# A change to a kernel

A Trainium2 kernel in raw Bass. Each change is traced through the code before it is run; then its result is given, and at the end why.

## The inputs

From the reference program:

~~~python
D_MODEL = 1024
BATCH = 1
SEQ = 1024
DEPTH = 1
HEAD_DIM = 64
BLOCK = 128
NEG_INF = -1e30
A_HEADS = 8
A_KV_HEADS = 2
A_WINDOW = 128
B_HEADS = 8
B_PATTERNS = ((128, 1), (512, 4), (2048, 16))
C_HEADS = 8
IDX_HEADS = 4
IDX_DIM = 64
TOPK_MAX = 256
D_HEADS = 8
N_BRANCH = 4
BRANCH_WIDTH = 8 * HEAD_DIM
N_ALIBI_HEADS = A_HEADS + B_HEADS + C_HEADS
D_FF = 2816
CONV_WIDTH = 3
LN_EPS = 1e-5
DEEPNORM_ALPHA = (2 * DEPTH) ** 0.25
DEEPNORM_BETA = (8 * DEPTH) ** -0.25
IN_SPLIT_SIZES = (
    A_HEADS * HEAD_DIM, A_KV_HEADS * HEAD_DIM, A_KV_HEADS * HEAD_DIM,
    B_HEADS * HEAD_DIM, B_HEADS * HEAD_DIM, B_HEADS * HEAD_DIM,
    C_HEADS * HEAD_DIM, HEAD_DIM, HEAD_DIM, IDX_HEADS * IDX_DIM, IDX_DIM, IDX_HEADS,
    D_HEADS * HEAD_DIM, D_HEADS * HEAD_DIM, D_HEADS * HEAD_DIM, D_HEADS,
)
IN_WIDTH = sum(IN_SPLIT_SIZES)
kernel_name = "hybrid_gated_parallel_mixer_deepnorm"
_drawn_inputs = setup_inputs
def setup_inputs(seed: int = 0) -> dict:
    key = jax.random.key(seed)
    ks = jax.random.split(key, 17)
    nrm = lambda k, shape, scale: jax.random.normal(k, shape, jnp.float32) * scale
    return {
        "x": nrm(ks[0], (BATCH, SEQ, D_MODEL), 1.0),
        "w_in": nrm(ks[1], (DEPTH, D_MODEL, IN_WIDTH), D_MODEL ** -0.5),
        "b_forget": jnp.linspace(1.0, 6.0, D_HEADS, dtype=jnp.float32)[None] + nrm(ks[2], (DEPTH, D_HEADS), 0.1),
        "sinks": nrm(ks[3], (DEPTH, A_HEADS), 0.5),
        "w_branch": nrm(ks[4], (DEPTH, N_BRANCH, BRANCH_WIDTH, D_MODEL), BRANCH_WIDTH ** -0.5),
        "w_gate": nrm(ks[5], (DEPTH, D_MODEL, N_BRANCH * D_MODEL), D_MODEL ** -0.5),
        "b_gate": nrm(ks[6], (DEPTH, N_BRANCH * D_MODEL), 0.1),
        "w_out": nrm(ks[7], (DEPTH, D_MODEL, D_MODEL), DEEPNORM_BETA * D_MODEL ** -0.5),
        "ln1_g": 1.0 + nrm(ks[8], (DEPTH, D_MODEL), 0.02),
        "ln1_b": nrm(ks[9], (DEPTH, D_MODEL), 0.02),
        "w_up": nrm(ks[10], (DEPTH, D_MODEL, D_FF), D_MODEL ** -0.5),
        "w_ffn_gate": nrm(ks[11], (DEPTH, D_MODEL, D_FF), D_MODEL ** -0.5),
        "conv_w": nrm(ks[12], (DEPTH, CONV_WIDTH, D_FF), CONV_WIDTH ** -0.5),
        "conv_b": nrm(ks[13], (DEPTH, D_FF), 0.02),
        "w_down": nrm(ks[14], (DEPTH, D_FF, D_MODEL), DEEPNORM_BETA * D_FF ** -0.5),
        "ln2_g": 1.0 + nrm(ks[15], (DEPTH, D_MODEL), 0.02),
        "ln2_b": nrm(ks[16], (DEPTH, D_MODEL), 0.02),
    }
def setup_inputs(seed=0):
    import zlib
    import numpy as np
    out = dict(_drawn_inputs(seed))
    spreads = {}
    factors = {'sinks': 6.62,
     'b_gate': 7.101,
     'ln1_g': 2.854,
     'ln1_b': 2.708,
     'conv_b': 8.0,
     'ln2_g': 2.863,
     'ln2_b': 2.858}
    for name, (base, spread) in spreads.items():
        noise = np.random.default_rng([zlib.crc32(name.encode()), seed]).standard_normal(out[name].shape)
        drawn = base * np.exp(spread * noise) if base else spread * noise
        out[name] = jnp.asarray(drawn.astype(out[name].dtype))
    for name, factor in factors.items():
        out[name] = (out[name] * factor).astype(out[name].dtype)
    return out
~~~

## The kernel

This version passes the check below. Parts that the changes do not touch are left out, as marked.

~~~python
import math
from contextlib import ExitStack
import numpy as np
import concourse.bass as bass
from concourse import mybir
F32 = mybir.dt.float32
F32R = mybir.dt.float32r
BF16 = mybir.dt.bfloat16
U32 = mybir.dt.uint32
U8 = mybir.dt.uint8
ALU = mybir.AluOpType
ACT = mybir.ActivationFunctionType
P = 128
D_MODEL = 1024
SEQ = 1024
NTOK = SEQ // P
NKT = D_MODEL // P
HALF = 512
HD = 64
HEADS = 8
BRANCH_WIDTH = HEADS * HD
IDX_HEADS = 4
TOPK = 256
D_FF = 2816
NFF = D_FF // P
NCONV = 3
H_SLOTS = 8
# ... lines 28 to 30 left out
A, B, C, D = range(4)
# ... lines 32 to 38 left out
SLOPES = {A: SLOPE[0::3], B: SLOPE[1::3], C: SLOPE[2::3]}
SCALE = HD ** -0.5
IW_ROW = HD + HEADS
DIST0 = SEQ - P
FIRST_TOPK = TOPK // P
# ... lines 44 to 49 left out
PT_SLOTS = 3
# ... lines 51 to 61 left out
    def next(self, k=1):
        self.n += k
        return self.n
# ... lines 65 to 87 left out
BANK_OF = [sorted(set(_banks), key=_banks.index).index(g) for g in _banks]
# ... lines 89 to 91 left out
    return br in (B, D) or (br, pr) == (A, 0)
# ... lines 93 to 109 left out
    elif br in (B, D):
# ... lines 111 to 127 left out
    if br in (B, D):
        return g == 1 or (pr < PAIRS - 1 and g in (7, 18))
    return g == 3 and (br, pr) != (C, 0)
def topk_at(br, g):
    return {B: (4, 5, 7, 8, 9, 12, 16, 18, 20), A: (1, 3, 8)}.get(br, ()).count(g)
def steps():
    out = [("x",), ("ik_f_iw",), ("iq", 0), ("iq", 1), ("iw",), ("scores",)]
    for nb, br in enumerate(BRANCH_ORDER):
        if br == C:
# ... lines 137 to 144 stand in the diff
        out += [("v_c",)] if br == C else [("v", br, 0)]
        out += [("attn", br, pr) for pr in range(PAIRS)]
        out += [("osplit", br), ("merge", br, nb == 0)]
    out += [("outproj",), ("up",), ("down",)]
# ... lines 149 to 155 left out
def build_layer(nc, x, w_in, b_forget, sinks, w_branch, w_gate, b_gate, w_out, ln1_g, ln1_b,
# ... lines 157 to 159 left out
    def sem(name):
        return ctx.enter_context(nc.semaphore(name))
    def sb(name, shape, dt=F32, scope=ctx):
        return scope.enter_context(nc.sbuf_tensor(name, shape, dt))
    with ctx:
        act_hi = sb("act_hi", [P, NKT, SEQ], F32R)
        act_lo = sb("act_lo", [P, NKT, SEQ], F32R)
# ... lines 167 to 171 left out
        gate_bias = sb("gate_bias", [P, 4 * NKT])
        convw = sb("convw", [P, NCONV, NFF])
        convb = sb("convb", [P, NFF])
# ... lines 175 to 177 left out
        heads = sb("heads", [P, 8, SEQ], F32R, mixer)
        o_t = sb("o_t", [P, 4, SEQ], F32, mixer)
        score = sb("score", [P, SC_COLS], F32, mixer)
        prob = sb("prob", [P, 3, SEQ], F32, mixer)
        pt_hi = sb("pt_hi", [P, PT_SLOTS, HALF], F32R, mixer)
        pt_lo = sb("pt_lo", [P, PT_SLOTS, HALF], F32R, mixer)
# ... lines 184 to 187 left out
        ident_b = sb("ident_b", [P, P], BF16, mixer)
        causal_b = sb("causal_b", [P, P], BF16, mixer)
        causal_neg = sb("causal_neg", [P, P], F32, mixer)
        iw_t = sb("iw_t", [P, NTOK, IDX_HEADS], F32, mixer)
        forget = sb("forget", [P, 1], F32, mixer)
# ... lines 193 to 198 stand in the diff
        gelu_s = sb("gelu_s", [P, SEQ], F32, ffn)
        ffn.close()
        projection = ExitStack()
        wo_late = sb("wo_late", [P, 2, 4, D_MODEL], F32R, projection)
        wo_early = sb("wo_early", [P, 2, 4, D_MODEL], F32R, projection)
# ... lines 204 to 206 left out
        pair = [ctx.enter_context(nc.psum_tensor(f"pair{k}", [P, 1024], F32)) for k in range(2)]
        chunk2 = ctx.enter_context(nc.psum_tensor("chunk2", [P, 1024], F32))
        obank2 = ctx.enter_context(nc.psum_tensor("obank2", [P, 1024], F32))
        chunk = [chunk2[:, 0:HALF], chunk2[:, HALF:1024]]
        obank = [obank2[:, 0:HALF], obank2[:, HALF:1024]]
        c_dram = nc.dram_tensor("c_forget", [HEADS, SEQ], F32, kind="Internal").ap()
        x_loaded = [sem(f"x_loaded{t}") for t in range(NTOK)]
        params_loaded = sem("params_loaded")
        late_params = sem("late_params")
        ident_ready = sem("ident_ready")
        consts_ready = sem("consts_ready")
        raw_loaded = [sem(f"raw_loaded{k}") for k in range(2)]
        hi_ready = sem("hi_ready")
        lo_ready = sem("lo_ready")
        down_used = sem("down_used")
        pair_full = [sem(f"pair_full{k}") for k in range(2)]
        pair_free = [sem(f"pair_free{k}") for k in range(2)]
        q_placed = sem("q_placed")
# ... lines 225 to 230 stand in the diff
        obank_free = sem("obank_free")
        act_part = sem("act_part")
        vec_step = sem("vec_step")
        act_step = sem("act_step")
        pool_step = sem("pool_step")
        exp_done = sem("exp_done")
        rsum_ready = sem("rsum_ready")
        prob_ready = sem("prob_ready")
        pv_used = sem("pv_used")
        vec_part = sem("vec_part")
        c_ready = sem("c_ready")
        c_stored = sem("c_stored")
        c_bias = [sem(f"c_bias{k}") for k in range(2)]
        bias_used = sem("bias_used")
        split_done = sem("split_done")
        ln_loaded = sem("ln_loaded")
        out_ready = sem("out_ready")
        scaled = sem("scaled")
        out_shifted = sem("out_shifted")
        out_stored = sem("out_stored")
        block = ctx.enter_context(nc.Block())
        junk = {where: free.bitcast(U8).rearrange("p (s x) -> p s x", s=2) for where, free in
                (("merge", o_top[:, :]), (B, mid[:, 6, 0:HALF]), (A, prob[:, 0, HALF:SEQ]))}
        v_view = heads[:, 6:8, :].rearrange("p s x -> p (s x)").rearrange(
            "p (t h c) -> p t h c", h=2, c=P)
# ... lines 256 to 261 stand in the diff
        ring_list = []
        split_order = []
        tile_released = []
        def ln_stat(t):
# ... lines 266 to 284 left out
        def half_cols(h):
            return slice(h * HALF, (h + 1) * HALF)
# ... lines 287 to 295 left out
        def w_tile(src, c0, cols, kt=NKT):
# ... lines 297 to 340 left out
        for step in STEPS:
# ... lines 342 to 350 left out
        def split_into(part, g):
            kt, cols, k_out = ring_list[g]
            return (w_hi, w_lo)[part][:, split_index[g] % 2, 0:kt * cols] if k_out is None else wo_tile(part, k_out)
        @block.tensor
        def _(pe):
            ring, chunks, obanks, pvs = Tally(), Tally(), Tally(), Tally()
            tiles, halves, splits, probs = (Tally(), Tally()), Tally(), Tally(), Tally()
# ... lines 358 to 364 stand in the diff
                u = chunks.next() - 1
                if u >= 2:
                    pe.wait_ge(chunk_free, u - 1)
                return chunk[u % 2]
            def weights(kt, cols):
                g = ring.next() - 1
                pe.wait_ge(hi_ready, g + 1)
                pe.wait_ge(lo_ready, g + 1)
                n = split_index[g]
                return ring_view(w_hi, n, kt, cols), ring_view(w_lo, n, kt, cols)
# ... lines 375 to 377 left out
            def project_parts(tile, x_hi, x_lo, kt=NKT, cols=P, arriving=False):
                hi, lo = weights(kt, cols)
                dst = next_pair(tile)
                use = tiles[tile].n
                for s in range(0, SEQ, HALF):
                    for k in range(kt):
                        if arriving and s == 0:
                            pe.wait_ge(split_done, splits.next())
                        for n, (w, a) in enumerate(((hi, x_hi), (hi, x_lo), (lo, x_hi))):
                            last = nc.tensor.matmul(dst[0:cols, s:s + HALF], w[:, k, :], a[:, k, s:s + HALF],
                                                    start=(k == 0 and n == 0), stop=(k == kt - 1 and n == 2))
                        if k % 2 == 1 and (s == 0 or k < kt - 1):
                            yield
                last.then_inc(pair_full[tile], 1)
                tile_released.append((pair_full[tile], use))
            def project_halves():
                hi, lo = weights(NKT, P)
                for s in (0, HALF):
# ... lines 396 to 398 left out
                    for k in range(NKT):
                        for n, (w, a) in enumerate(((hi, act_hi), (hi, act_lo), (lo, act_hi))):
                            last = nc.tensor.matmul(pair[1][:, s:s + HALF], w[:, k, :], a[:, k, s:s + HALF],
                                                    start=(k == 0 and n == 0), stop=(k == NKT - 1 and n == 2))
                        if k == NKT - 1:
                            last.then_inc(half_full, 1)
# ... lines 405 to 410 stand in the diff
                        between(1)
                    t = next_chunk()
                    for j in range(4):
                        last = nc.tensor.transpose(t[:, j * P:(j + 1) * P],
                                                   src[:, (4 * c + j) * P:(4 * c + j + 1) * P], ident[:])
                    last.then_inc(chunk_full, 1)
            def stacked_scores(tile, q, k_hi, k_lo, n, mask_at=None, at=0, beside=0):
                dst = next_pair(tile, beside)[:, at:SEQ]
                for s, m in pieces(n):
                    masked = mask_at is not None and s <= mask_at < s + m
                    nc.tensor.matmul(dst[:, s:s + m], q, k_hi[:, s:s + m], start=True, stop=False)
                    last = nc.tensor.matmul(dst[:, s:s + m], q, k_lo[:, s:s + m], start=False, stop=not masked)
                    if masked:
                        last = nc.tensor.matmul(dst[:, mask_at:mask_at + P], ident_b[:], causal_b[:],
                                                start=False, stop=True)
                last.then_inc(pair_full[tile], 1)
            def scores(br, pr, u):
                h, e, i, k0, n = units_of(br, pr)[u]
                kv = {A: h // 4, C: 0}.get(br, e)
                stacked_scores(0, heads[:, e, i * P:(i + 1) * P],
                               heads[:, 2 + 2 * kv, k0 * P:k0 * P + n], heads[:, 3 + 2 * kv, k0 * P:k0 * P + n],
                               n, i * P if br == D else None, score_at(br, u), scores_beside(br, pr, u))
            def attention(br, pr, filler):
# ... lines 434 to 436 left out
                def transposes(j, c):
# ... lines 438 to 441 left out
                    for kb, halves in group_chunks(br, j)[c]:
                        for w in halves:
                            s = (kb - units[2 * j + w][3]) * P
                            last = nc.tensor.transpose(t[:, at:at + P], prob_slot(br, 2 * j + w)[:, s:s + P], ident[:])
                            at += P
                    last.then_inc(chunk_full, 1)
                def values(j, c):
# ... lines 449 to 455 left out
                    slot = (pvs.next() - 1) % PT_SLOTS
                    pe.wait_ge(chunk_free, chunk_base[j] + c + 1)
                    at = 0
                    for b, (kb, halves) in enumerate(chunks_of[c]):
# ... lines 460 to 463 left out
                        for w, part in enumerate((pt_hi, pt_lo)):
                            last = nc.tensor.matmul(obank[BANK_OF[j] % 2][:, q0:q0 + width], v,
# ... lines 466 to 469 left out
                    if c < len(chunks_of) - 1 or not BANK_EDGE[j][1]:
                        last.then_inc(pv_used, 1)
                    else:
                        last.then_inc(obank_full, 1)
                def fill(parts):
                    for _ in range(parts):
                        next(filler, None)
                chunk_base = chunk_bases(br, pr, chunks.n)
                if (br, pr) == (C, 0):
                    fill(2)
                    scores(br, pr, 0)
                    scores(br, pr, 1)
                if pr == 0:
                    scores(br, pr, 2)
# ... lines 484 to 493 stand in the diff
                    fill(2)
                for g in range(len(stream) + 2):
                    j, c = stream[g] if g < len(stream) else (NGROUPS, 1)
                    for p, u in asked(br, pr, g):
# ... lines 498 to 505 left out
                    if g == 2:
                        pe.wait_ge(chunk_free, chunk_base[1])
# ... lines 508 to 524 left out
            for at, step in enumerate(STEPS):
                kind = step[0]
                if kind == "x":
                    first = []
                    for t in range(NTOK):
                        pe.wait_ge(x_loaded[t], 16)
                        for c in range(2):
                            dst = next_chunk()
                            for j in range(4):
                                k = 4 * c + j
                                last = nc.tensor.transpose(dst[:, j * P:(j + 1) * P],
                                                           mid[:, t, k * P:(k + 1) * P], ident[:])
                            last.then_inc(chunk_full, 1)
                        if t == NTOK // 2 - 1:
                            pe.wait_ge(chunk_free, chunks.n)
# ... lines 540 to 543 left out
                    pe.wait_ge(chunk_free, chunks.n)
                    for tile in first:
                        for _part in tile:
                            pass
                    early.update((at + 1, at + 2))
# ... lines 549 to 556 stand in the diff
                        next(tile)
                    scores(step[1], step[2], 0)
                    next(tile)
                    next(tile)
                    scores(step[1], step[2], 1)
                    for _part in tile:
                        pass
                elif kind == "kv_c":
                    project(1, act_hi, act_lo)
                elif kind == "iw":
                    pe.wait_ge(pair_free[0], tiles[0].n - 1)
                    transpose_tokens(staged)
                elif kind == "v_c":
# ... lines 570 to 583 stand in the diff
                    for dt in range(1, NKT):
                        project(gate_tile(dt), act_hi, act_lo)
                        if step[1] == D and dt >= 4:
                            skip_wo_tile()
                        project(branch_tile(dt - 1), o_hi, o_lo, kt=O_TILES, arriving=dt == 1)
                    project(branch_tile(NKT - 1), o_hi, o_lo, kt=O_TILES)
                elif kind == "outproj":
                    for _k in range(4, NKT):
                        skip_wo_tile()
                    def transpose_x1(t):
                        pe.wait_ge(split_done, merged + NKT + t + 1)
                        for c in range(2):
                            dst = next_chunk()
                            for j in range(4):
                                k = 4 * c + j
                                last = nc.tensor.transpose(dst[:, j * P:(j + 1) * P],
                                                           mid[:, t, k * P:(k + 1) * P], ident[:])
                            last.then_inc(chunk_full, 1)
                    merged = splits.n
                    for t in range(NTOK):
                        dst = next_pair((t + 1) % 2)
                        for k in range(NKT):
# ... lines 606 to 609 left out
                            for m, (a, w) in enumerate(((act_hi, 0), (act_hi, 1), (act_lo, 0))):
                                for s in (0, HALF):
                                    last = nc.tensor.matmul(dst[:, s:s + HALF], a[:, k, t * P:(t + 1) * P],
# ... lines 613 to 632 left out
                elif kind == "down":
                    banks = [pair[1], pair[0], chunk2, obank2]
                    for half in range(2):
# ... lines 636 to 640 left out
                        for t, k in order:
# ... lines 642 to 654 left out
                            hi, lo = rows[k]
                            slot = (half * NFF + k) % H_SLOTS
                            for s in (0, HALF):
                                for m, (l, r) in enumerate(((h_hi, hi), (h_hi, lo), (h_lo, hi))):
                                    last = nc.tensor.matmul(banks[t][:, s:s + HALF],
# ... lines 660 to 672 left out
        def _(sp):
            ring = Tally()
            def load_weights(source):
                dram, kt, cols, _k = source
                g = ring.next() - 1
                if g >= 2:
                    sp.wait_ge(lo_ready, g - 1)
# ... lines 680 to 685 left out
            for t in range(NTOK):
# ... lines 687 to 689 left out
                sp.dma_start(mid[:, t, :], x[0, t * P:(t + 1) * P, :]).then_inc(x_loaded[t], 16)
            def forget_bias(h):
                if h == 0:
                    sp.wait_ge(c_stored, 16)
                sp.wait_ge(bias_used, h + 1)
                sp.dma_start((bias, dist)[h % 2][:, :], c_dram[h].partition_broadcast(P)
                             ).then_inc(c_bias[h % 2], 16)
            for step in STEPS[3:]:
                late = step[0] == "attn" and step[1] == D and 0 < step[2] < PAIRS - 1
                for n, source in enumerate(ring_sources(step)):
# ... lines 700 to 705 stand in the diff
                if step[0] == "attn" and step[1] == D:
                    if step[2] < PAIRS - 1:
                        forget_bias(2 * step[2] + 2)
                    else:
                        forget_bias(2 * step[2] + 1)
                if step[0] == "outproj":
                    for t in range(NTOK):
                        sp.wait_ge(split_done, O_SPLITS + t + 1)
                        sp.dma_start(mid[:, t, :], x[0, t * P:(t + 1) * P, :]).then_inc(x_loaded[t], 16)
            for t in range(NTOK):
                if 4 <= t < NTOK - 1:
                    sp.wait_ge(out_shifted, t - 3)
                else:
                    sp.wait_ge(out_ready, min(t + 1, 5))
                sp.dma_start(out[0, t * P:(t + 1) * P, :], mid[:, t, :]).then_inc(out_stored, 16)
            sp.wait_ge(out_stored, 16 * NTOK)
        @block.scalar
        def _(act):
            ring, chunks, obanks, pts, vparts = Tally(), Tally(), Tally(), Tally(), Tally()
            tiles, halves, staged_at = (Tally(), Tally()), Tally(), {}
# ... lines 726 to 737 left out
            def ahead():
                if ring.n < len(ring_list):
                    split_weights()
# ... lines 741 to 743 left out
            def pair_in(k):
                act.wait_ge(pair_full[k], tiles[k].next())
                return pair[k]
# ... lines 747 to 753 left out
            def part(dst, src, func=ACT.Copy, **kw):
                nc.scalar.activation(dst, src, func, **kw).then_inc(act_part, 1)
# ... lines 756 to 780 left out
            def q_hi(br, pr, e, src, cols=slice(0, SEQ)):
                part(heads[0:HD, e, cols], src, scale=q_scale(br, 2 * pr + e))
            def k_hi(e, src, rows=(0, 1), cols=slice(0, SEQ)):
                for r in rows:
                    part(heads[r * HD:(r + 1) * HD, 2 + 2 * e, cols], src)
# ... lines 786 to 859 left out
            for step in STEPS:
                kind = step[0]
                if kind == "x":
                    for t in range(NTOK):
                        if t == 3:
                            split_weights(2)
                        for c in range(2):
                            src = chunk_in()
                            part(act_hi[:, 4 * c:4 * c + 4, t * P:(t + 1) * P],
                                 src.rearrange("p (k t) -> p k t", k=4))
# ... lines 870 to 894 stand in the diff
                        act.wait_ge(vec_part, vparts.next())
                        nc.scalar.activation(prob[rows, 0, :], prob[rows, 0, :], ACT.Exp, scale=-1.0
                                             ).then_inc(act_step, 1)
                        act.wait_ge(act_step, 1)
# ... lines 899 to 932 stand in the diff
                    act.wait_ge(obank_free, obanks.n)
                    part(o_hi[:, O_TILES - 1, :], o_t[:, O_TILES - 1, :])
                elif kind == "merge":
                    first = split_index[ring.n - 1] - 1
                    for dt in range(NKT):
                        src = pair_in(gate_tile(dt))
                        ahead_of(first + max(2 * dt - 1, 0) + 2)
                        if step[2] and dt == 0:
                            act.wait_ge(late_params, 16 * (2 + NCONV))
                        if dt >= 2:
                            act.wait_ge(pair_free[1], tiles[1].n)
# ... lines 944 to 956 left out
                elif kind == "outproj":
                    for k in range(NKT):
                        act.wait_ge(pair_free[branch_tile(k)], tiles[branch_tile(k)].n - (k < NKT - 2))
# ... lines 960 to 1066 left out
        def _(dve):
# ... lines 1068 to 1074 left out
            def pair_in(k):
                dve.wait_ge(pair_full[k], tiles[k].next())
                return pair[k]
# ... lines 1078 to 1084 left out
            def act_wrote():
                dve.wait_ge(act_part, parts.next())
# ... lines 1087 to 1124 left out
            def topk_distances():
# ... lines 1126 to 1128 left out
                for i in range(FIRST_TOPK, NTOK):
# ... lines 1130 to 1143 left out
                    yield
                    own(nc.vector.scalar_tensor_tensor(left, s, limit[:, b:b + 1], left, ALU.is_lt, ALU.add))
                    yield
                    own(nc.vector.scalar_tensor_tensor(s, left, HUGE, dist[:, DIST0 - i * P:SEQ], ALU.mult, ALU.max))
                    yield
# ... lines 1149 to 1167 stand in the diff
                if HEAD_EDGE[u][0]:
                    dve.wait_ge(pair_free[0], tiles[0].n)
                    if br == A and e == 0 and pr > 0:
                        for head in range(2):
# ... lines 1172 to 1174 left out
                scale = 1.0
# ... lines 1176 to 1181 left out
                else:
                    scale = SLOPES[C][h]
                    add = dist_a[:, 2 * P - n:2 * P] if i < FIRST_TOPK else score[:, SC_OFF[i]:SC_OFF[i] + n]
                src = pair_in(0)[:, score_at(br, u):SEQ]
                nc.vector.tensor_tensor_reduce(
                    out=prob_slot(br, u)[:, 0:n], in0=src[:, 0:n], in1=add, scale=scale,
                    scalar=sink_neg[:, h:h + 1] if br == A else 3e38, op0=ALU.add, op1=ALU.min,
                    accum_out=att_stat(0, u)).then_inc(pair_free[0], 1)
                if br == D and HEAD_EDGE[u][1]:
                    dve.wait_ge(pair_free[0], tiles[0].n)
# ... lines 1192 to 1197 left out
            def q_lo(br, pr, e, src, cols=slice(0, SEQ)):
                act_wrote()
                return nc.vector.scalar_tensor_tensor(
                    heads[HD:P, e, cols], src, q_scale(br, 2 * pr + e),
                    heads[0:HD, e, cols].bitcast(F32), ALU.mult, ALU.subtract)
            def k_lo(e, src, rows=(0, 1), cols=slice(0, SEQ)):
                for r in rows:
                    last = lo_part(heads[r * HD:(r + 1) * HD, 3 + 2 * e, cols], src,
                                   heads[r * HD:(r + 1) * HD, 2 + 2 * e, cols], len(rows) if r == rows[0] else 0)
                return last
            def place(br, pr, what, h):
# ... lines 1209 to 1212 left out
                elif what == "q0" and br in (A, C):
                    ins = q_lo(br, pr, 0, half_in(h)[0:HD, :], half_cols(h))
# ... lines 1215 to 1307 left out
            def lo_part(dst, src, hi, waits=1):
                for _ in range(waits):
                    act_wrote()
                return nc.vector.scalar_tensor_tensor(dst, src, 1.0, hi.bitcast(F32), ALU.mult, ALU.subtract)
# ... lines 1312 to 1342 left out
            def topk_parts(parts, where):
                topk_where[0] = where
                if where == "merge" and obanks.n:
                    dve.wait_ge(obank_free, obanks.n)
# ... lines 1347 to 1349 left out
            for step in STEPS:
# ... lines 1351 to 1353 left out
                if kind == "kv_c":
                    topk_parts(10 ** 6, "merge")
                    own(nc.vector.tensor_copy(dist_a[:], dist[:, SEQ - 2 * P:SEQ]))
                if kind == "x":
                    for t in range(NTOK):
                        for c in range(2):
                            src = chunk_in()
# ... lines 1361 to 1371 stand in the diff
                elif kind == "iq":
# ... lines 1373 to 1385 stand in the diff
                    k_lo(1, src[HD:P, :]).then_inc(pair_free[k], 1)
# ... lines 1387 to 1395 stand in the diff
                        forget_sums()
                elif kind in ("iw", "v_c"):
                    for c in range(2):
                        t = chunk_in().rearrange("p (t c) -> p t c", c=P)
                        b = slice(4 * c, 4 * c + 4)
                        if kind == "v_c":
                            lo_part(v_view1[:, b, HD:P], t[:, :, HD:P], v_view1[:, b, 0:HD]).then_inc(chunk_free, 1)
                        else:
                            nc.vector.tensor_copy(iw_t[:, b, :], t[:, :, IW_ROW:IW_ROW + IDX_HEADS]).then_inc(chunk_free, 1)
                elif kind == "v":
                    if step[1] != D:
                        for e in range(2):
                            make_bias(step[1], step[2], e)
# ... lines 1409 to 1435 stand in the diff
                    for k in range(2, O_TILES):
                        lo_part(o_lo[:, k, :], o_t[:, k, :], o_hi[:, k, :], k - 2).then_inc(split_done, 1)
                elif kind == "merge":
                    def gated(dt):
                        gate, tile = prob[:, dt % 2, :], branch_tile(dt)
                        src = pair_in(tile)
                        if step[2]:
                            nc.vector.tensor_tensor(mid[:, dt, :], src[:, :], gate, ALU.mult).then_inc(pair_free[tile], 1)
                        else:
                            own(nc.vector.tensor_tensor(gate, src[:, :], gate, ALU.mult))
                            nc.vector.scalar_tensor_tensor(mid[:, dt, :], mid[:, dt, :], 1.0, gate, ALU.mult, ALU.add
                                                           ).then_inc(pair_free[tile], 1)
                    for dt in range(NKT):
                        tiles[gate_tile(dt)].next()
                        act_wrote()
                        signal(gate_tile(dt)).then_inc(pair_free[gate_tile(dt)], 1)
                        if step[1] == D and dt == NKT - 1:
                            for k in range(4):
                                lo_part(act_lo[:, k, :], mid[:, k, :], act_hi[:, k, :]).then_inc(split_done, 1)
# ... lines 1455 to 1494 left out
                elif kind == "down":
                    banks = [pair[1], pair[0], chunk2, obank2]
                    def residual(t):
# ... lines 1498 to 1506 left out
                        nc.vector.scalar_tensor_tensor(mid[:, t, :], mid[:, t, :], ALPHA, banks[t % 4][:, :],
                                                       ALU.mult, ALU.add).then_inc(free, k)
                        dve.wait_ge(free, (tiles[1], tiles[0], chunks, obanks)[t % 4].n)
# ... lines 1510 to 1527 left out
                            ln_scale(t - 2, 2).then_inc(scaled, 1)
                    own(ln_scale(NTOK - 1, 2))
                    ln_shift(NTOK - 1, 2).then_inc(out_ready, 1)
def bank_closes(br, j, c):
# ... lines 1532 to 1538 stand in the diff
        for j, c in chunk_stream(step[1]):
            if not bank_closes(step[1], j, c):
                pv += 1
                out.append(("pv", pv))
            else:
# ... lines 1544 to 1548 left out
def kernel(**inputs):
# ... lines 1550 to 1553 left out
    for name in _INS:
        a = np.ascontiguousarray(inputs[name])
        arrays[f"in_{name}"] = a
        args.append(nc.dram_tensor(f"in_{name}", a.shape, mybir.dt.from_np(a.dtype), kind="ExternalInput").ap())
    args.append(nc.dram_tensor("layer_out", (1, SEQ, D_MODEL), F32, kind="ExternalOutput").ap())
# ... lines 1559 to 1561 left out
~~~

## The check

Each version is built for the chip and then run in the instruction-level simulator with its race detector on. The run must end, and the outputs must be finite and agree with the reference within bounds. A version can fail by a data race, a semaphore race, a deadlock, NaN or inf, wrong values, a read of memory that it has not written, or a refusal by the build. The simulator fills memory that was never written with NaN and refuses most reads of bytes that still belong to an earlier tile.

## Change 1, to the kernel above

~~~diff
--- before.py
+++ after.py
@@ -137,8 +137,6 @@
             out += [("kv_c",)]
         if br == A:
             out += [("k", A, 0)]
-        if br == B:
-            out += [("lncount",)]
         out += [("q", br, 0)]
         if br in (B, D):
             out += [("k", br, 0)]
@@ -193,6 +191,10 @@
         sink = sb("sink", [P, HEADS], F32, mixer)
         sink_neg = sb("sink_neg", [P, HEADS], F32, mixer)
         mixer.close()
+        indexer = ExitStack()
+        sb("heads_of_pair", [P, 8, SEQ], F32R, indexer)
+        iq_t = sb("iq_t", [P, 4, SEQ], F32R, indexer)
+        indexer.close()
         ffn = ExitStack()
         h_t = sb("h_t", [P, NFF, SEQ], F32, ffn)
         conv_s = sb("conv_s", [P, SEQ], F32, ffn)
@@ -225,6 +227,7 @@
         k_placed = sem("k_placed")
         half_full = sem("half_full")
         half_free = sem("half_free")
+        relu_done = sem("relu_done")
         chunk_full = sem("chunk_full")
         chunk_free = sem("chunk_free")
         obank_full = sem("obank_full")
@@ -256,6 +259,8 @@
         v_view1 = heads[:, 6:8, :].rearrange("p s x -> p (s x)")[:, 0:NTOK * P].rearrange(
             "p (t c) -> p t c", c=P)
         staged = prob[:, 2, :]
+        ik_hi = pt_hi[:, 0:2, :].rearrange("p s x -> p (s x)")
+        ik_lo = pt_lo[:, 0:2, :].rearrange("p s x -> p (s x)")
         def stage(br):
             return {B: mid[:, 3, :], D: score[:, 3 * SEQ:4 * SEQ]}.get(br, staged)
         o_hi, o_lo = heads[:, 0:4, :], heads[:, 4:8, :]
@@ -358,7 +363,7 @@
             queries, keys = Tally(), Tally()
             def next_pair(k, beside=0):
                 u = tiles[k].next() - 1 - beside
-                if u >= 1:
+                if u >= 1 and beside <= 1:
                     pe.wait_ge(pair_free[k], u)
                 return pair[k]
             def next_chunk():
@@ -405,6 +410,27 @@
                         if k % 2 == 1:
                             yield
                     tile_released.extend([(half_full, u + 1)] * (s > 0))
+            def project_banks(banks, full):
+                hi, lo = weights(NKT, P)
+                for s in range(2):
+                    for k in range(NKT):
+                        for n, (w, a) in enumerate(((hi, act_hi), (hi, act_lo), (lo, act_hi))):
+                            last = nc.tensor.matmul(banks[s], w[:, k, :], a[:, k, half_cols(s)],
+                                                    start=(k == 0 and n == 0), stop=(k == NKT - 1 and n == 2))
+                        if k == NKT - 1:
+                            last.then_inc(full, 1)
+                        if k % 2 == 1:
+                            yield
+            def first_projections():
+                yield from project_parts(1, act_hi, act_lo)
+                yield True
+                pe.wait_ge(chunk_free, chunks.n)
+                chunks.next(2)
+                yield from project_banks(chunk, chunk_full)
+                tile_released.append((chunk_full, chunks.n))
+                obanks.next(2)
+                yield from project_banks(obank, obank_full)
+                tile_released.append((obank_full, obanks.n))
             def transpose_tokens(src, between=None):
                 for c in range(2):
                     if c == 1 and between is not None:
@@ -484,10 +510,14 @@
                     scores(br, pr, 3)
                 if beside_v(br, pr):
                     staged_all = (pair_free[1], tiles[1].n) if pr == 0 else (half_free, halves.n)
+                    if (br, pr) == (B, 0):
+                        staged_all = obank_free, obanks.n
+                        fill(1)
                     transposes(0, 0)
                     if pr == 0:
                         pe.wait_ge(*staged_all)
-                    fill(1)
+                    if (br, pr) != (B, 0):
+                        fill(1)
                     pe.wait_ge(*staged_all)
                     transpose_tokens(stage(br), fill)
                 else:
@@ -549,8 +579,14 @@
                 elif kind == "iq":
                     if at not in early:
                         project(0, act_hi, act_lo)
-                elif kind in ("q", "k"):
+                elif kind in ("q", "k") and step[1] != B:
                     project(role[kind, step[1]], act_hi, act_lo)
+                elif step == ("v", B, 0):
+                    pe.wait_ge(pair_free[0], tiles[0].n)
+                    pe.wait_ge(pair_free[1], tiles[1].n)
+                    pe.wait_ge(chunk_free, chunks.n)
+                    scores(B, 0, 0)
+                    scores(B, 0, 1)
                 elif kind == "v":
                     tile = project_parts(1, act_hi, act_lo)
                     for _part in range(NKT // 2 + 1):
@@ -570,14 +606,19 @@
                     pe.wait_ge(pair_free[1], tiles[1].n)
                     transpose_tokens(staged)
                 elif kind == "scores":
+                    tiles_of_b = first_projections()
+                    next(tiles_of_b)
+                    next(tiles_of_b)
                     pe.wait_ge(consts_ready, 1)
-                    pe.wait_ge(chunk_free, chunks.n)
                     pe.wait_ge(pair_free[0], tiles[0].n)
-                    pe.wait_ge(pair_free[1], tiles[1].n)
                     for i in range(FIRST_TOPK, NTOK):
                         for h in range(IDX_HEADS):
-                            stacked_scores((h + 1) % 2, heads[:, (0, 1, 4, 5)[h], i * P:(i + 1) * P],
-                                           heads[:, 2, :], heads[:, 3, :], (i + 1) * P)
+                            n = IDX_HEADS * (i - FIRST_TOPK) + h
+                            if n >= 1:
+                                pe.wait_ge(relu_done, n)
+                            stacked_scores(0, iq_t[:, h, i * P:(i + 1) * P], ik_hi, ik_lo, (i + 1) * P,
+                                           beside=n + 1)
+                            next(tiles_of_b, None)
                 elif kind == "attn":
                     attention(step[1], step[2], filler_of(step[1], step[2]))
                 elif kind == "merge":
@@ -700,6 +741,14 @@
                     if n == 1 and late:
                         forget_bias(2 * step[2] + 1)
                     load_weights(source)
+                if step == ("attn", B, 0):
+                    sp.dma_start(gate_bias[:, :], b_gate[0].rearrange("(c p) -> p c", p=P),
+                                 allow_slow_non_contiguous=True).then_inc(late_params, 16)
+                    sp.dma_start(convb[:, :], conv_b[0].rearrange("(c p) -> p c", p=P),
+                                 allow_slow_non_contiguous=True).then_inc(late_params, 16)
+                    for j in range(NCONV):
+                        sp.dma_start(convw[:, j, :], conv_w[0, j].rearrange("(c p) -> p c", p=P),
+                                     allow_slow_non_contiguous=True).then_inc(late_params, 16)
                 if step == ("v", D, 0):
                     forget_bias(0)
                     forget_bias(1)
@@ -870,25 +919,26 @@
                 elif kind == "iq":
                     src = pair_in(1 - step[1])
                     for e in range(2):
-                        part(heads[0:HD, (0, 4)[step[1]] + e, :], src[e * HD:(e + 1) * HD, :], scale=SCALE)
+                        part(iq_t[0:HD, 2 * step[1] + e, :], src[e * HD:(e + 1) * HD, :], scale=SCALE)
                     ahead()
                     if step[1] == 0:
                         act.wait_ge(c_ready, 1)
                         act.dma_start(c_dram, prob[HD:HD + HEADS, 0, :]).then_inc(c_stored, 16)
-                elif kind == "q":
-                    src = pair_in(step[1] in (B, D))
+                elif kind == "q" and step[1] != B:
+                    src = pair_in(step[1] == D)
                     for e in range(2):
                         q_hi(step[1], step[2], e, src[e * HD:(e + 1) * HD, :])
                     ahead()
-                elif kind == "k":
+                elif kind == "k" and step[1] != B:
                     src = pair_in(step[1] == A)
                     for e in range(2):
                         k_hi(e, src[e * HD:(e + 1) * HD, :])
                     ahead()
                 elif kind in ("ik_f_iw", "kv_c"):
                     src = pair_in(kind == "kv_c")
+                    hi = ik_hi if kind == "ik_f_iw" else heads[:, 2, :]
                     for r in range(2):
-                        part(heads[r * HD:(r + 1) * HD, 2, :], src[0:HD, :])
+                        part(hi[r * HD:(r + 1) * HD, :], src[0:HD, :])
                     ahead()
                     if kind == "ik_f_iw":
                         rows = slice(HD, HD + HEADS)
@@ -899,34 +949,38 @@
                         part(prob[rows, 0, :], prob[rows, 0, :], ACT.Ln, bias=1.0)
                 elif kind == "iw":
                     chunks.next(2)
-                    act.dma_start(gate_bias[:, :], b_gate[0].rearrange("(c p) -> p c", p=P),
-                                  allow_slow_non_contiguous=True).then_inc(late_params, 16)
-                    act.dma_start(convb[:, :], conv_b[0].rearrange("(c p) -> p c", p=P),
-                                  allow_slow_non_contiguous=True).then_inc(late_params, 16)
-                    for j in range(NCONV):
-                        act.dma_start(convw[:, j, :], conv_w[0, j].rearrange("(c p) -> p c", p=P),
-                                      allow_slow_non_contiguous=True).then_inc(late_params, 16)
                 elif kind == "v_c":
                     for c in range(2):
                         t = chunk_in().rearrange("p (t c) -> p t c", c=P)
                         part(v_view1[:, 4 * c:4 * c + 4, 0:HD], t[:, :, HD:P])
                 elif kind == "v":
-                    tiles[1].next()
+                    if step[1] != B:
+                        tiles[1].next()
                     for u in range(2):
                         exps(step[1], step[2], u)
                 elif kind == "scores":
-                    n_s = 0
                     for i in range(FIRST_TOPK, NTOK):
                         n = (i + 1) * P
                         for h in range(IDX_HEADS):
-                            k = (h + 1) % 2
-                            src = pair_in(k)
-                            if n_s < 2:
+                            unit = IDX_HEADS * (i - FIRST_TOPK) + h
+                            src = pair_in(0)
+                            if unit < 2:
                                 act.wait_ge(c_stored, 16)
                             else:
-                                act.wait_ge(pair_free[k], tiles[k].n - 1)
-                            part(prob[:, n_s % 2, 0:n], src[:, 0:n], ACT.Relu)
-                            n_s += 1
+                                act.wait_ge(pair_free[0], tiles[0].n - 2)
+                            nc.scalar.activation(prob[:, unit % 2, 0:n], src[:, 0:n], ACT.Relu).then_inc(relu_done, 1)
+                            if unit in (8, 9):
+                                q = pair_in(1) if unit == 8 else q
+                                e = unit - 8
+                                q_hi(B, 0, e, q[e * HD:(e + 1) * HD, :])
+                            elif unit in (16, 17):
+                                if unit == 16:
+                                    act.wait_ge(chunk_full, chunks.next(2))
+                                e = unit - 16
+                                k_hi(e, chunk2[e * HD:(e + 1) * HD, :])
+                            elif unit in (10, 18):
+                                ahead()
+                    obanks.next(2)
                 elif kind == "attn":
                     attention(step[1], step[2])
                 elif kind == "osplit":
@@ -1149,19 +1203,30 @@
             def ln_counts():
                 count, tmp, di = mid[:, 0, :], mid[:, 1, :], mid[:, 2, :].bitcast(U32)
                 own(nc.vector.tensor_scalar(mid[:, 3, :], dist[:], 4096.0, None, ALU.min))
+                yield
                 own(nc.vector.tensor_copy(di, mid[:, 3, :]))
+                yield
                 own(nc.vector.tensor_scalar(count, dist[:], 128.0, None, ALU.is_le))
+                yield
                 for window, dil in ((512, 4), (2048, 16)):
                     own(nc.vector.tensor_scalar(tmp.bitcast(U32), di, dil - 1, None, ALU.bitwise_and))
+                    yield
                     own(nc.vector.tensor_copy(mid[:, 4, :], tmp.bitcast(U32)))
+                    yield
                     own(nc.vector.tensor_scalar(mid[:, 4, :], mid[:, 4, :], 0.0, None, ALU.is_equal))
+                    yield
                     own(nc.vector.scalar_tensor_tensor(tmp, dist[:], float(window), mid[:, 4, :],
                                                        ALU.is_le, ALU.mult))
+                    yield
                     own(nc.vector.tensor_tensor(count, count, tmp, ALU.add))
+                    yield
                 own(nc.vector.tensor_scalar(tmp, count, 0.0, HUGE, ALU.is_equal, ALU.mult))
+                yield
                 for c in (2, 3):
                     own(nc.vector.tensor_scalar(mid[:, 4, :], count, float(c), -math.log(c), ALU.is_equal, ALU.mult))
+                    yield
                     own(nc.vector.tensor_tensor(tmp, tmp, mid[:, 4, :], ALU.add))
+                    yield
             def biased(br, pr, u):
                 units = units_of(br, pr)
                 h, e, i, k0, n = units[u]
@@ -1361,11 +1426,11 @@
                             k = slice(4 * c, 4 * c + 4)
                             lo_part(act_lo[:, k, t * P:(t + 1) * P], src.rearrange("p (k t) -> p k t", k=4),
                                     act_hi[:, k, t * P:(t + 1) * P]).then_inc(chunk_free, 1)
-                elif kind == "q":
+                elif kind == "q" and step[1] != B:
                     if step == ("q", D, 0):
                         dve.wait_ge(pair_free[0], tiles[0].n)
                         signal().then_inc(bias_used, 2)
-                    k = step[1] in (B, D)
+                    k = step[1] == D
                     src = pair_in(k)
                     q_lo(step[1], step[2], 0, src[0:HD, :])
                     q_lo(step[1], step[2], 1, src[HD:P, :]).then_inc(pair_free[k], 1)
@@ -1373,13 +1438,12 @@
                     k = 1 - step[1]
                     src = pair_in(k)
                     for e in range(2):
-                        slot = (0, 4)[step[1]] + e
                         act_wrote()
                         last = nc.vector.scalar_tensor_tensor(
-                            heads[HD:P, slot, :], src[e * HD:(e + 1) * HD, :], SCALE,
-                            heads[0:HD, slot, :].bitcast(F32), ALU.mult, ALU.subtract)
+                            iq_t[HD:P, 2 * step[1] + e, :], src[e * HD:(e + 1) * HD, :], SCALE,
+                            o_t[0:HD, 2 * step[1] + e, :], ALU.mult, ALU.subtract)
                     last.then_inc(pair_free[k], 1)
-                elif kind == "k":
+                elif kind == "k" and step[1] != B:
                     k = step[1] == A
                     src = pair_in(k)
                     k_lo(0, src[0:HD, :])
@@ -1387,9 +1451,9 @@
                 elif kind in ("ik_f_iw", "kv_c"):
                     k = kind == "kv_c"
                     src = pair_in(k)
+                    hi, lo = (heads[:, 2, :], heads[:, 3, :]) if k else (ik_hi, ik_lo)
                     for r in range(2):
-                        lo_part(heads[r * HD:(r + 1) * HD, 3, :], src[0:HD, :],
-                                heads[r * HD:(r + 1) * HD, 2, :], 2 * (1 - r))
+                        lo_part(lo[r * HD:(r + 1) * HD, :], src[0:HD, :], hi[r * HD:(r + 1) * HD, :], 2 * (1 - r))
                     nc.vector.tensor_copy(staged, src[:, :]).then_inc(pair_free[k], 1)
                     if kind == "ik_f_iw":
                         dve.wait_ge(pair_free[k], tiles[k].n)
@@ -1409,27 +1473,49 @@
                     for u in range(2):
                         biased(step[1], step[2], u)
                     inverse(step[1], 0)
-                    src = pair_in(1)
-                    nc.vector.tensor_copy(stage(step[1]), src[:, :]).then_inc(pair_free[1], 1)
+                    if step[1] == B:
+                        dve.wait_ge(obank_full, obanks.next())
+                        nc.vector.tensor_copy(stage(B)[:, half_cols(1)], obank[1]).then_inc(obank_free, 1)
+                    else:
+                        src = pair_in(1)
+                        nc.vector.tensor_copy(stage(step[1]), src[:, :]).then_inc(pair_free[1], 1)
                 elif kind == "scores":
+                    counts = ln_counts()
                     for i in range(FIRST_TOPK, NTOK):
                         n = (i + 1) * P
                         s = score[:, SC_OFF[i]:SC_OFF[i] + n]
                         for h in range(IDX_HEADS):
-                            k = (h + 1) % 2
-                            pair_in(k)
-                            act_wrote()
-                            r = prob[:, h % 2, 0:n]
+                            unit = IDX_HEADS * (i - FIRST_TOPK) + h
+                            tiles[0].next()
+                            dve.wait_ge(relu_done, unit + 1)
+                            r = prob[:, unit % 2, 0:n]
                             w = iw_t[:, i, h:h + 1]
                             if h == 0:
                                 ins = nc.vector.tensor_scalar(s, r, w, None, ALU.mult)
                             else:
                                 ins = nc.vector.scalar_tensor_tensor(s, r, w, s, ALU.mult, ALU.add)
-                            ins.then_inc(pair_free[k], 1)
-                            dve.wait_ge(pair_free[k], tiles[k].n)
+                            ins.then_inc(pair_free[0], 1)
+                            dve.wait_ge(pair_free[0], tiles[0].n)
+                            if unit in (8, 9):
+                                q = pair_in(1) if unit == 8 else q
+                                e = unit - 8
+                                ins = q_lo(B, 0, e, q[e * HD:(e + 1) * HD, :])
+                                if e == 1:
+                                    ins.then_inc(pair_free[1], 1)
+                            elif unit in (16, 17):
+                                if unit == 16:
+                                    dve.wait_ge(chunk_full, chunks.next(2))
+                                e = unit - 16
+                                ins = k_lo(e, chunk2[e * HD:(e + 1) * HD, :])
+                                if e == 1:
+                                    ins.then_inc(chunk_free, 2)
+                            else:
+                                next(counts, None)
                         own(nc.vector.tensor_tensor(s[:, n - P:n], s[:, n - P:n], causal_neg[:], ALU.add))
-                elif kind == "lncount":
-                    ln_counts()
+                    for _part in counts:
+                        pass
+                    dve.wait_ge(obank_full, obanks.next())
+                    nc.vector.tensor_copy(stage(B)[:, half_cols(0)], obank[0]).then_inc(obank_free, 1)
                 elif kind == "attn":
                     attention(step[1], step[2])
                 elif kind == "osplit":
@@ -1532,7 +1618,7 @@
     return BANK_EDGE[j][1] and c == len(group_chunks(br, j)) - 1
 def released_chunks():
     out = []
-    pv = banks = 0
+    pv, banks = 0, 2
     for step in steps():
         if step[0] != "attn":
             continue
~~~

### Trace

1. The hunks in order:
 - `steps()` loses `("lncount",)`.
 - `indexer` scope: `heads_of_pair`, then `iq_t` [P,4,SEQ], over closed mixer space.
 - New semaphore `relu_done`. Views `ik_hi`, `ik_lo` on slots 0:2 of `pt_hi`, `pt_lo`.
 - PE: `next_pair` skips its wait for `beside > 1`. `project_banks` and `first_projections` put q of B in pair[1], k in chunk2, v in obank2. The `scores` units all use pair[0], and `pe.wait_ge(chunk_free, chunks.n)` leaves that step. `v` of B is rewritten, and the staging wait uses `obank_free`.
 - SP: the five `late_params` DMAs come here from ACT's `iw`.
 - ACT: iq into `iq_t`, ik into `ik_hi`, B's q and k inside the score units 8, 9, 16, 17, `ahead()` at 10 and 18, `obanks.next(2)`.
 - DVE: `ln_counts` becomes a generator, B's q_lo and k_lo go in the same units, and the v halves are copied to mid slot 3.
 - `released_chunks` starts with banks = 2.

2. Aliasing. `iq_t` is written under that name, and the low part reads `o_t[0:HD, 2 * step[1] + e, :]`. `heads` is 8 slots of SEQ and `o_t` follows it. `heads_of_pair` is also 8 slots and `iq_t` follows, so the bytes agree if `heads` opens the mixer scope. The lines just before `heads` are left out. The printed sizes match, and o_t is F32 over the same 4-byte words. The next o_t writers come from attention, after these matmuls. `ik_hi` is 2 x 512 = 1024 columns; its next writers follow transposes that PE issues after unit 23.

3. Does the pair[0] handshake hold with only `relu_done`? Let T be tiles[0].n before the scores. Unit 0 has `pe.wait_ge(pair_free[0], tiles[0].n)` = T. Unit 1 waits `relu_done` 1 and unit 23 waits 23. Only ACT reads the pair, so PE overwrites it after the relu of the preceding unit. ACT at unit u, from unit 2 on, has n = T+u+1 and waits T+u-1, which DVE reaches on finishing unit u-2, the last reader of `prob[:, u % 2]`. DVE waits `relu_done` u+1. This holds for 12 and 23; units 0 and 1 wait `c_stored` instead.

4. Does the generator starve anyone? `project_parts` yields 4 + 3 = 7 times, and `yield True` is the 8th. Two nexts come before unit 0, and unit n performs next n+3. q's `pair_full[1]` is emitted on the 8th, at unit 5, and ACT wants it at unit 8. k takes nexts 9 to 16, ending at unit 13, and ACT wants it at unit 16. v takes nexts 17 to 24, ending at unit 21, and next 25 at unit 22 appends the release. Everything is emitted within 24 units.

5. Weights ring: indices 3, 4, 5 are q, k, v, the order of `steps()`. The splits of 3 and 4 come from the `ahead()` of iq 0 and iq 1. Split 5 is at ACT unit 10 and needs q released, given at unit 5; PE wants it at unit 14. Split 6 at unit 18 needs k released, given at unit 13. No cycle appears.

6. Part counts. `q_hi` makes one `act_part` and `q_lo` waits one. `k_hi` makes two and `k_lo` waits 2 then 0. The relus left `act_part` and DVE dropped the matching `act_wrote()`. chunk_free gains 2 at unit 17 for `chunks.next(2)`. obank counts are 2 on PE, 2 on ACT and 1 + 1 on DVE, with banks starting at 2. Parity of chunk and obank is unchanged.

7. `ln_counts` yields 3 + 10 + 1 + 4 = 18 times, and 20 units call it. Mid slot 3 is last read as scratch by the `tensor_copy(di, ...)`, long before `stage(B)` is written. dist is first read after relu 0, which follows PE's `consts_ready` wait. PE waits `obank_free` 2 before transposing the staged tokens.

8. PSUM neighbours: at units 16 and 17 ACT may read chunk2 rows 64 to 127 while DVE reads rows 0 to 63, which are different quadrants. The obank[0] copy on DVE can meet only other banks written by PE.

9. `late_params` on SP: five DMAs of 16 make 80, as in `16 * (2 + NCONV)`. They are placed before the first merge.

10. What went with the removed `pe.wait_ge(chunk_free, chunks.n)`? In `iw` DVE runs `nc.vector.tensor_copy(iw_t[:, b, :], ...)` with `then_inc(chunk_free, 1)` and does not wait for it. In `scores` DVE reads `w = iw_t[:, i, h:h + 1]` as a pointer scalar. The old chain was: iw copies, chunk_free 18 (16 from x plus 2), PE's wait, scores, pair_full, DVE. The pair_full wait thus also proved the iw copies complete.

11. Does another chain replace it for unit 0? DVE waits `relu_done` 1. ACT's relu 0 needs pair_full[0] and `c_stored`, which stem from PE and from the forget work before iw. PE before unit 0 waits pair_free[1] (iq 0), the ring's ready semaphores for index 3 (split before iw), `consts_ready`, and pair_free[0] for iq 1. The last of these is incremented by DVE before the iw copies. The iw transposes waited chunk_free 15 and 16, which are x's chunks. Nothing printed reaches 17 or 18.

12. The wait returns inside `first_projections` after `yield True`, executed by the 9th next, after unit 6's matmuls. From unit 7 the chain exists again. Unit 0 reads `iw_t[:, 2]`, written by the c = 0 copy, with no semaphore ordering them. The read at unit 8 of i = 4 is covered.

13. Does in-order DVE issue close it? The Trainium skill's VectorE page states that the DRAIN does not make a same-engine read-after-write safe and that a pointer scalar can be read stale. It also says one intervening op removes the staleness on silicon. Here the c = 1 copy intervenes, so values would likely be right, but no ordering edge results. The kernel otherwise pays for such edges: `own(...)`, and `dve.wait_ge(pair_free[0], tiles[0].n)` after every accumulation. The few DVE lines left out at the head of the step loop could hold a wait; none printed does.

14. Weighing: the counts, the ring, the aliases and the banks all close. The open item is the iw_t write against the unit 0 scalar read on DVE, unordered on every schedule. The forecast is that the race detector reports this at the first score unit. The remaining doubt is whether it accepts queue order with another op between.

Verdict before the run: it fails with a data race (chance of passing: 35 in 100).

### Result

The version read memory that it had not written, or went out of bounds.

~~~text
RuntimeError: Attempt to read data for sbuf tensor o_t (id: 19) accessed memory that's potentially conflicting with
  - iq_t (line 161, 
~~~

## Trying a fix

The message says that a read through `o_t` (id 19) met bytes that may conflict with `iq_t`; its text is cut after line 161. In DVE's `iq` step, the change made the low part subtract `o_t[0:HD, 2 * step[1] + e, :]`. ACT had just written those bytes as `iq_t[0:HD, 2 * step[1] + e, :]`. Matching addresses and 4-byte sizes do not give `o_t` ownership of them. The repair must read under the writer's name: `iq_t[...].bitcast(F32)`, as the old line did with `heads`. The other printed views need no such change. Steps 10 to 12 also left the `iw_t` copies unordered before the first score scalar. DVE can wait on its own `chunk_free` count there, so PE's moved wait stays where the change put it.

~~~diff
--- before.py
+++ after.py
@@ -1442,5 +1442,5 @@
                         last = nc.vector.scalar_tensor_tensor(
                             iq_t[HD:P, 2 * step[1] + e, :], src[e * HD:(e + 1) * HD, :], SCALE,
-                            o_t[0:HD, 2 * step[1] + e, :], ALU.mult, ALU.subtract)
+                            iq_t[0:HD, 2 * step[1] + e, :].bitcast(F32), ALU.mult, ALU.subtract)
                     last.then_inc(pair_free[k], 1)
                 elif kind == "k" and step[1] != B:
@@ -1482,4 +1482,5 @@
                 elif kind == "scores":
                     counts = ln_counts()
+                    dve.wait_ge(chunk_free, chunks.n)
                     for i in range(FIRST_TOPK, NTOK):
                         n = (i + 1) * P
~~~

The low part now reads the tensor that ACT wrote, with the same bytes and dtype, so the reported conflict goes. The added wait is for 18: sixteen increments from `x` and two from `iw`, all made by DVE before it, so it cannot block PE's schedule. No space is added. The remaining risk is a second fault in the moved projections, the reused bytes or a left-out wait, since the run stopped early. Chance of passing: 69 in 100.

The patched version passed the check.

The pass confirms that reading under the name `iq_t` is accepted and that the wait for 18 brings no deadlock. It does not prove the wait necessary, since no run tested either hunk alone; the patched version was not run on a chip. The first hunk orders nothing: it changes only the name of the read. If `iq_t` lies where `o_t` lay, which rests on left-out lines, the program reads the same bytes as before and only the check is quieted. The second hunk orders the `iw_t` copies before the scalar reads. The patch undoes no part of the change. The wait also covers the c = 1 copy, though unit 0 needs only the c = 0 copy.

## Why change 1 failed

The simulator ties written bytes to a tensor's name, and step 2 checked only the address. The rule comes from the stated check and the message. Before the change, `heads` was the name of both the write and the read, so no second owner existed.

`iq_t` is allocated after `mixer.close()`, behind `heads_of_pair`, which has the shape of `heads`. It therefore likely falls on the place of `o_t`; the lines just before `heads` are left out. A chip has addresses and no tensor names, and `act_wrote()` orders the write before the read. The refused read would then likely return the right words there.

The `iw_t` read rests on another rule: on one engine, issue order alone does not make a later read of an earlier write safe, also for a pointer scalar. As step 13 notes, one intervening op removed the staleness where it was measured, and the c = 1 copy stands between the c = 0 copy and unit 0, so a chip would likely read the right weights here even without the wait. PE's wait on `chunk_free` before the first score supplied that before the change. No run shows whether the check reports its absence.

The trace in hindsight. The verdict of failure was right, but the forecast kind, a data race at the first score unit, was wrong. Step 2 quoted the fatal operand, asked only whether `iq_t` and `o_t` cover the same words, and closed on that. Step 14 carried this on by counting the aliases among the things that close. The `iq` step precedes `scores`, so this fault is met before any race there.

Steps 10 to 13 named a missing wait. Their counts hold: chunk_free reaches 18, the iw transposes wait for 15 and 16, and the moved wait returns after unit 6's matmuls. The patched version has that order again, because DVE runs `dve.wait_ge(chunk_free, chunks.n)` before the first score read. Whether the race detector would report it alone is not known from the runs. The other recounts, 18 yields against 20 free units and the eighth next at unit 5, also hold.

To carry over. When a change puts a new tensor over the bytes of a closed scope, check each read for the name under which those bytes were last written; in this simulator a matching address does not make a read under the old name legal.
